# A change to a kernel

A Trainium2 kernel in raw Bass. Each change is traced through the code before it is run; then its result is given, and at the end why.

## The inputs

From the reference program:

~~~python
D_MODEL = 1024
BATCH = 1
SEQ = 512
DEPTH = 1
HEAD_DIM = 64
DIL_CONFIGS = ((128, 1), (512, 4), (2048, 16))
N_DIL_GROUPS = 3
DIL_HEADS = 4
DIL_WIDTH = DIL_HEADS * HEAD_DIM
MOBA_HEADS = 8
MOBA_WIDTH = MOBA_HEADS * HEAD_DIM
MOBA_BLOCK = 256
MOBA_TOPK = 3
MOBA_QCHUNK = 16
RMS_EPS = 1e-6
NEG_INF = -1e30
SPLIT_SIZES = (N_DIL_GROUPS * 3 * DIL_WIDTH, DIL_WIDTH, 3 * MOBA_WIDTH, MOBA_WIDTH, D_MODEL, D_MODEL)
IN_COLS = N_DIL_GROUPS * 3 * DIL_WIDTH + DIL_WIDTH + 4 * MOBA_WIDTH + 2 * D_MODEL
kernel_name = 'hybrid_dilated_moba_gated'
_drawn_inputs = setup_inputs
def setup_inputs(seed: int = 0) -> dict:
    key = jax.random.key(seed)
    ks = jax.random.split(key, 8)
    x = jax.random.normal(ks[0], (BATCH, SEQ, D_MODEL), jnp.float32)
    norm_g = 1.0 + 0.05 * jax.random.normal(ks[1], (DEPTH, D_MODEL), jnp.float32)
    w_in = jax.random.normal(ks[2], (DEPTH, D_MODEL, IN_COLS), jnp.float32) * D_MODEL ** -0.5
    b_merge = 0.1 * jax.random.normal(ks[3], (DEPTH, 2 * D_MODEL), jnp.float32)
    w_pa = jax.random.normal(ks[4], (DEPTH, DIL_WIDTH, D_MODEL), jnp.float32) * DIL_WIDTH ** -0.5
    w_pb = jax.random.normal(ks[5], (DEPTH, MOBA_WIDTH, D_MODEL), jnp.float32) * MOBA_WIDTH ** -0.5
    w_out = jax.random.normal(ks[6], (DEPTH, D_MODEL, D_MODEL), jnp.float32) * D_MODEL ** -0.5
    final_g = 1.0 + 0.05 * jax.random.normal(ks[7], (D_MODEL,), jnp.float32)
    return {'x': x, 'norm_g': norm_g, 'w_in': w_in, 'b_merge': b_merge,
            'w_pa': w_pa, 'w_pb': w_pb, 'w_out': w_out, 'final_g': final_g}
def setup_inputs(seed=0):
    import zlib
    import numpy as np
    out = dict(_drawn_inputs(seed))
    spreads = {}
    factors = {'norm_g': 3.942, 'b_merge': 8.0}
    for name, (base, spread) in spreads.items():
        noise = np.random.default_rng([zlib.crc32(name.encode()), seed]).standard_normal(out[name].shape)
        drawn = base * np.exp(spread * noise) if base else spread * noise
        out[name] = jnp.asarray(drawn.astype(out[name].dtype))
    for name, factor in factors.items():
        out[name] = (out[name] * factor).astype(out[name].dtype)
    return out
~~~

## The kernel

This version passes the check below. Parts that the changes do not touch are left out, as marked.

~~~python
from contextlib import ExitStack
import concourse.bass as bass
from concourse import mybir
import numpy as np
F32 = mybir.dt.float32
F32R = mybir.dt.float32r
I32 = mybir.dt.int32
ALU = mybir.AluOpType
ACT = mybir.ActivationFunctionType
AX = mybir.AxisListType
P = 128
SEQ = 512
# ... lines 13 to 36 left out
SLOPE = slopes(NDIL * HU) + slopes(2 * HU)
CHUNKS = []
for u, kind in enumerate(UNITS):
    q = u * 3 * UW if u < NDIL else C_B + (u - NDIL) * UW
    w = UW if u < NDIL else 2 * UW
    CHUNKS += [("k", q + w), ("q", q), ("v", q + 2 * w)] if u == 0 else [("v", q + 2 * w), ("k", q + w), ("q", q)]
CHUNKS += [("z", C_ZA), ("z", C_ZB), ("z", C_ZB + UW)]
NZ0 = 2 * 3 * NU
NR0 = NZ0 + 6
ND = D // P
CHUNKS += [("ra", C_RA), ("rb", C_RB)]
NS = 2 * len(CHUNKS)
SEVEN = [(b, c) for c in range(1, ND // 2) for b in range(2)]
NSEV = len(SEVEN)
PARTS = [part for q in range(NSEV) for part in (("y", q), ("r", q))] + [("y", d) for d in range(NSEV, ND)]
OPS = []
for kind, c in PARTS:
    OPS += [(kind, c, p) for p in range(7 if kind == "r" else 2)]
OP_OF = {op: o for o, op in enumerate(OPS)}
R_DONE = OP_OF[("r", NSEV - 1, 6)] + 1
NSLOT = 8
AHEAD = 6
LOADS = [("w", c) for c in range(len(CHUNKS))]
for part in PARTS:
    LOADS += [part]
    LOADS += [("out", 0)] if part == ("r", NSEV - 1) else []
LOADS += [("out", c) for c in (1, 2)]
OUT_QUARTERS = [(0, 0), (1, 0), (1, 1)]
SPLITS = []
for kind, c in LOADS[len(CHUNKS):]:
    if kind == "out":
        SPLITS += [("wo", 2 * c + e) for e in range(2)]
    else:
        SPLITS += [op for op in OPS if op[:2] == (kind, c)]
VLOWS = [item for item in SPLITS if item[0] == "r" and item[2] in (1, 2, 3, 5)]
SPLIT_OF = {item: m for m, item in enumerate(SPLITS)}
DUE = {}
for m in reversed(range(len(SPLITS))):
    item = SPLITS[m]
    if item[0] != "wo":
        DUE[item] = OP_OF[item] - AHEAD + (item[0] == "r" and item[2] == 3)
    elif item[1] < 2:
        DUE[item] = DUE[SPLITS[m + 1]]
    else:
        DUE[item] = len(OPS) + 10
# ... lines 82 to 88 stand in the diff
COEF_LOAD = 18
W_PLACES = [(12, 1), (13, 1), (14, 1), (15, 1), (16, 0), (16, 1), (17, 1), (18, 1), (19, 1), (20, 1), (21, 1), (22, 0)]
W_END = (22, 1)
W_KEPT = [0, 1, 3]
NWS = len(W_PLACES)
NWB = 5
THIRD_SLOTS = [14, 16, 18, 20]
W_LOADS = [9, 10, 11, 12]
ZERO_SLOT = 23
NRAW = 3
FIRST_K = 4
HALVED = 2
WARM = 14
NRING = 4
SKEW = 8
APART = 64
RING = 2 * (2 * KT_D * P + APART)
LOAD_OF = {item: n for n, item in enumerate(LOADS)}
def step_kind(n):
    return CHUNKS[n // 2][0]
def unit_step(u, kind, j):
    return 2 * [c[0] for c in CHUNKS[:3 * (u + 1)]].index(kind, 3 * u) + j
def stacks_before(n):
    return 2 * sum(1 for m in range(n) if stacks(m))
def k_stacks_before(n):
    return 2 * sum(1 for m in range(n) if stacks(m) and step_kind(m) == "k")
def q_stacks_before(n):
    return 2 * sum(1 for m in range(n) if stacks(m) and step_kind(m) == "q")
def pbank(n):
    return n % 2
def stacks(n):
    return n < 6 * NU and step_kind(n) in "kq"
def last_user(n):
    return n - 2 if n >= 2 else None
def in_residues(n):
    return n < 6 * NU and step_kind(n) == "v" and UNITS[n // 6] in (QUAD, HEX)
def residue_values_before(n):
    return sum(1 for m in range(n) if in_residues(m))
def taken_count(n):
    return sum(1 for m in range(n + 1)
               if m % 2 == n % 2 and not stacks(m) and not in_residues(m))
def fills(kind):
    if kind == FULL:
        return [(0, P * (i + 1), [(i, 0, 0, P * (i + 1))]) for i in range(TT)]
    if kind == BAND:
# ... lines 134 to 204 left out
def hybrid_layer_program(nc, x, norm_g, w_in, b_merge, w_pa, w_pb, w_out, final_g, out):
# ... lines 206 to 210 left out
    with top:
# ... lines 212 to 268 left out
        probs = sb("probs", [P, 2, 1280], F32, astack)
# ... lines 270 to 402 left out
        folded_lo = sem("folded_lo")
# ... lines 404 to 460 left out
        w_out_t = w_out.rearrange("(i k p) c -> p i k c", i=2, p=P)
        x_t = x.rearrange("b (n p) d -> p (b n) d", p=P)
        out_t = out.rearrange("b (n p) d -> p (b n) d", p=P)
        def raw_waits(item, half=0):
            if item == ("w", 0):
                return first_half_in[half], 16
            n = LOAD_OF[item]
            count = 0
            for m in range(n % NRAW, n + 1, NRAW):
                count += 0 if m == 0 else 32 if LOADS[m][0] == "y" else 16
            return raw_in[n % NRAW], count
        def splits_before(n):
            return sum({"w": 2, "r": 7, "y": 2, "out": 2}[k] for k, _ in LOADS[:n + 1])
        def lows_wait(eng, count):
            by_vector = sum(1 for item in SPLITS[:max(count - NS, 0)] if item in VLOWS)
            eng.wait_ge(lo_ready, count - by_vector)
            if by_vector:
                eng.wait_ge(lo_by_vector, by_vector)
        def split_count(item):
            return NS + SPLIT_OF[item] + 1
        def raw_half(n):
            slot = LOAD_OF[("w", n // 2)] % NRAW
            kt = KT_D
            return raw[:, slot, :].rearrange("p (k c) -> p k c", k=kt)[:, :, P * (n % 2):P * (n % 2) + P], kt
        def quarter(q, i, j):
            t = raw[:, LOAD_OF[("r", q)] % NRAW, :].rearrange("p (k c) -> p k c", k=KT_D)
            return t[:, 4 * i:4 * i + 4, P * j:P * j + P]
        def sum_bank(e):
            return ps[:, TB + e, :].rearrange("p (k c) -> p k c", k=4)
        def op_source(op):
            kind, c, p = op
            if kind == "r":
                return (quarter(c, 0, 0), sum_bank(1), sum_bank(0), sum_bank(0), quarter(c, 1, 0), sum_bank(1),
                        quarter(c, 1, 1))[p]
            t = raw[:, LOAD_OF[("y", c)] % NRAW, 0:6 * P].rearrange("p (k c) -> p k c", k=6)
            return t[:, 3 * p:3 * p + 3, :]
        def slot_of(t, o):
            kt = 4 if OPS[o][0] == "r" else 3
            at = 4 * P * (o % NSLOT)
            return t[:, at:at + kt * P].rearrange("p (k c) -> p k c", k=kt)
        def slot_free_wait(eng, o):
            if o < NSLOT:
                eng.wait_ge(projected, NS - 3 + o // 2)
            else:
                eng.wait_ge(consumed, o - NSLOT + 1)
# ... lines 506 to 511 stand in the diff
        def gate(b, c, j):
            return gate_first[:, 2 * b + j, :] if c == 0 else gates[:, 4 * (c - 1) + 2 * b + j, :]
        def merged_part(part, d):
            c, at = d // 2, 2 * (part == "hi") + d % 2
            return merged_first[:, at, :] if c == 0 else merged_rest[:, 4 * (c - 1) + at, :]
        def ring_at(n):
            return KT_D * P * (n % NRING) + APART * (n % NRING // 2) + (SKEW if step_kind(n) == "v" else 0)
        def ring(t, n, kt):
            at = ring_at(n)
            return t[:, at:at + kt * P].rearrange("p (k c) -> p k c", k=kt)
        def raw_out(m):
            t = raw[:, LOAD_OF[("out", m // 2)] % NRAW, :].rearrange("p (k c) -> p k c", k=4)
            return t[:, 2 * (m % 2):2 * (m % 2) + 2, :]
        def wo_quarter(c):
            return wo_second if c == 1 else wo_first
        def wo(part, m):
            return wo_quarter(m // 2)[:, part == "lo", 2 * (m % 2):2 * (m % 2) + 2, :]
        def wq(k, i, j):
            return wq_raw[:, k % 2, i, 512 * j:512 * j + 512]
        def merged_pair(part, c, i):
            at = 2 * (part == "hi")
            t = merged_first[:, at:at + 2, :] if c == 0 else merged_rest[:, 4 * (c - 1) + at:4 * (c - 1) + at + 2, :]
            return t[:, :, 256 * i:256 * i + 256].bitcast(F32)
        MS_BANK = [2, 4, 0, 4]
        MS_TERMS = [3, 2, 3, 2]
        MS_ORDER = [2, 0, 1, 3]
        MS_SPLIT = [2, 1, 0, 3]
        def ms_full_count(n, c, terms):
            return 2 * sum(MS_TERMS[m] for m in MS_ORDER[:MS_ORDER.index(n)]) + MS_TERMS[n] * c + terms
        def ms_split_count(n, c):
            return 2 * MS_SPLIT.index(n) + c + 1
        def ws_place(j):
            b = j % NWB
            return ws_parts[:, b - 2, :, :] if b > 1 else (ws_fifth if b else ws_fourth)[:, :, :]
        def third_place(k):
            return (third_again if k % 2 else third_parts)[:, :, :]
        def ws_stored(eng):
            for b in range(NWB):
                eng.wait_ge(ws_out[b], 16 * len(range(b, NWS, NWB)))
            for b in range(2):
                eng.wait_ge(third_out[b], 32)
        def ms_bank(n, c):
            return ps[:, MS_BANK[n] + c, :].rearrange("p (k t) -> p k t", k=2)
        def ms_part(n, part, c):
            return folded[:, n, part == "lo", 2 * c:2 * c + 2, :]
# ... lines 557 to 607 left out
        def _(sp):
# ... lines 609 to 617 left out
            def copy_keys(n):
                j = n % 2
                for e in range(2):
                    same, other = halves(e)
                    sp.wait_ge(k_low, k_stacks_before(n) + e + 1)
                    heads = KTs[:, 2 * j + e, :, :].bitcast(F32)
                    sp.dma_start(heads[other, :, :], heads[same, :, :]).then_inc(k_copied[j], 16)
            def store_fold(m):
                sp.wait_ge(folded_lo, m + 1)
# ... lines 627 to 726 left out
        def _(pool):
# ... lines 728 to 736 left out
            def lows(n):
# ... lines 738 to 743 left out
                nc.gpsimd.tensor_tensor(ring(w_lo, n, kt), src, ring(w_hi, n, kt).bitcast(F32),
                                        ALU.subtract).then_inc(lo_ready, 1)
# ... lines 746 to 770 left out
            nc.gpsimd.tensor_tensor(lo[:, low_k, :], src[:, low_k, :], hi[:, low_k, :].bitcast(F32),
                                    ALU.subtract).then_inc(first_lo, 1)
            nc.gpsimd.tensor_copy(hi[:, high_k, :], src[:, high_k, :]).then_inc(hi_ready, 1)
            pool.wait_ge(hi_ready, 1)
            nc.gpsimd.tensor_tensor(lo[:, high_k, :], src[:, high_k, :], hi[:, high_k, :].bitcast(F32),
                                    ALU.subtract).then_inc(lo_ready, 1)
# ... lines 777 to 779 left out
            def normalise(h):
                pool.wait_ge(frec_ready, h.n - NDIL * HU + 1)
                for i, (at, n) in enumerate(h.rows):
                    row = probs[:, h.n % 2, at:at + n]
# ... lines 784 to 803 left out
            def split_low(item):
                pool.wait_ge(hi_ready, split_count(item))
                if item[0] == "wo":
                    k = item[1]
                    nc.gpsimd.tensor_tensor(wo("lo", k), raw_out(k), wo("hi", k).bitcast(F32),
                                            ALU.subtract).then_inc(lo_ready, 1)
# ... lines 810 to 812 left out
                nc.gpsimd.tensor_tensor(slot_of(w_lo, o), op_source(item), slot_of(w_hi, o).bitcast(F32),
                                        ALU.subtract).then_inc(lo_ready, 1)
            def third_sum(k):
# ... lines 816 to 820 left out
                nc.gpsimd.tensor_tensor(third_full[:, :], wq(k, 1, 1), wq(k, 0, 1),
                                        ALU.subtract).then_inc(third_ready, 1)
            def third_low(k):
                pool.wait_ge(third_hi, k + 1)
                hi, lo = (third_place(k)[:, e, :] for e in range(2))
                nc.gpsimd.tensor_tensor(lo, third_full[:, :], hi.bitcast(F32), ALU.subtract).then_inc(third_lo, 1)
# ... lines 827 to 875 left out
        def _(pe):
# ... lines 877 to 898 left out
            def term(out, k, kts, wh, wl, hh, hl, hh_count=0):
                if hh_count:
                    pe.wait_ge(hT_hi_ready, hh_count)
                pe.matmul(out, wh, hh, start=(k == 0), stop=False)
                pe.matmul(out, wl, hh, start=False, stop=False)
                if hh_count:
                    pe.wait_ge(hT_lo_ready, hh_count)
                return pe.matmul(out, wh, hl, start=False, stop=(k == kts - 1))
            def step_pieces(n):
# ... lines 908 to 930 left out
                def value_rows(i, ks):
                    t = 2 * (n % 2) + i
                    for k in ks:
                        hh, hl = (h[:, k, P * t:P * t + P] for h in (hT_hi, hT_lo))
                        wh, wl = (pair_ring(w, n)[:, :, P * k:P * k + P] for w in (w_hi, w_lo))
                        o = ps[:, pbank(n), UW * i:UW * i + UW].rearrange("p (j c) -> p j c", j=2)
                        pe.matmul(o, hh, wh, start=(k == 0), stop=False)
                        pe.matmul(o, hl, wh, start=False, stop=False)
                        last = pe.matmul(o, hh, wl, start=False, stop=(k == KT_D - 1))
# ... lines 940 to 985 left out
            def turns(h, f):
# ... lines 987 to 995 left out
                for b, (i, _, at) in enumerate(h.blocks[4 * f:4 * f + 4]):
# ... lines 997 to 1000 left out
                    last = pe.transpose(ps[:, TURN_BANKS[bank], P * b:P * b + P],
                                        probs[:, h.n % 2, at:at + P], ident[:, :])
# ... lines 1003 to 1044 left out
            for s in range(NS):
                score, turn = [], []
                if s in SCORES:
                    h = HEADS[SCORES[s]]
                    score = [lambda h=h, f=f: scores(h, f) for f in range(len(h.fills))]
                if s in TURNS:
                    h = HEADS[TURNS[s]]
                    turn = [lambda h=h, f=f: turns(h, f) for f in range(h.tfills)]
                between = score[:2]
                misc = [lambda m=m, at=at: turn_misc(m, at) for m, (slot, at) in enumerate(MISC) if slot == s]
                value = [lambda: values(HEADS[VALUES[s]])] if s in VALUES else []
                between += misc + value if score else [lambda: None] * 3 * len(value) + value + misc
                between += score[2:] + turn
                if score:
                    between += [lambda: None] * (KT_D - len(between))
                pieces = step_pieces(s)
                n, m = len(pieces), len(between)
                for i, piece in enumerate(pieces):
                    piece()
                    for other in between[m * i // n:m * (i + 1) // n]:
                        other()
            def split_wait(item):
                pe.wait_ge(hi_ready, split_count(item))
                lows_wait(pe, split_count(item))
            def product(o):
                _, q, p = OPS[o]
                out = product_out(q, p)
                split_wait(OPS[o])
                g = 7 * q + p
                if g == 0:
                    proj_taken_wait(pe, NS - 2)
                elif g == 1:
                    proj_taken_wait(pe, NS - 1)
                elif g == 2:
                    pe.wait_ge(values_taken, NH)
                elif g == 3:
                    pe.wait_ge(misc_taken, len(MISC))
                    pe.wait_ge(turn_taken[2], third_begun[0])
                else:
                    pe.wait_ge(taken[(g - 4) % 7], (g - 4) // 7 + 1)
                if p in FOLDED:
                    n = FOLDED[p]
                    if q == 0:
                        pe.wait_ge(folds_in[n], 16)
                    hh, hl = (folded[:, n, e, :, :] for e in range(2))
                else:
                    hh, hl = (h_quarter(t, *{0: (0, 0), 4: (0, 1), 5: (1, 1)}[p]) for t in (hT_hi, hT_lo))
# ... lines 1092 to 1099 stand in the diff
                split_wait(OPS[o])
                if half == 0:
                    if d == 0:
                        pe.wait_ge(gated_hi, 6)
                        pe.wait_ge(gated_lo, 6)
                        pe.wait_ge(masked, _s)
                        for b in range(2):
                            pe.wait_ge(turn_taken[b], bank_turns(b, _t))
                    elif d < ND - 1:
                        pe.wait_ge(mrg_lo_ready, d)
                    else:
                        lows_wait(pe, split_count(("r", NSEV - 1, 6)))
                wh, wl = slot_of(w_hi, o), slot_of(w_lo, o)
                for e in range(3):
                    k = 3 * half + e
                    b = k >= 2
                    last = term(ps[:, ybank(d) + b, :], k - 2 * b, 4 if b else 2, wh[:, e, :], wl[:, e, :],
                                gat_hi[:, k, :], gat_lo[:, k, :])
                last.then_inc(consumed, 1)
            for o, op in enumerate(OPS):
                (product if op[0] == "r" else branches)(o)
            def out_rows(product, t, bank, at, n):
                o = ps[:, bank, 0:n]
                for k in range(4):
                    if product in (1, 2, 4):
                        i = product == 4
                        lh, ll = (merged_part(part, k + 4 * (product != 1))[:, 256 * i + P * t:256 * i + P * t + P]
                                  for part in ("hi", "lo"))
                    else:
                        m = {5: 0, 6: 1, 7: 2, 3: 3}[product]
                        lh, ll = (folded[:, m, e, k, P * t:P * t + P] for e in range(2))
                    if product in (1, 2, 3):
                        rh, rl = (wo_quarter(product - 1)[:, e, k, at:at + n] for e in range(2))
                    else:
                        rh, rl = ({5: t_one, 6: t_two, 7: t_three, 4: t_three}[product][:, k, e, at:at + n]
                                  for e in range(2))
                    pe.matmul(o, lh, rh, start=(k == 0), stop=False)
                    pe.matmul(o, lh, rl, start=False, stop=False)
                    last = pe.matmul(o, ll, rh, start=False, stop=(k == 3))
                last.then_inc(out_ready, 1)
            def out_waits(product):
                if product == 1:
                    split_wait(("wo", 1))
                    pe.wait_ge(mrg_lo_ready, 4)
                    pe.wait_ge(u_three_ready, NSEV)
                    pe.wait_ge(c11_ready, NSEV)
# ... lines 1146 to 1175 left out
        def _(act):
# ... lines 1177 to 1205 left out
            def fold_high(n):
# ... lines 1207 to 1209 left out
                nc.scalar.copy(folded_early[:, EARLY_AT[n], 0, :, :], fold_full(n)).then_inc(folded_hi, 1)
            def ws_high(j):
                if j == 0:
                    act.wait_ge(folded_lo, 4)
# ... lines 1214 to 1252 left out
            act.dma_start(vecs[0:8, :], norm_g.rearrange("l (k p) -> (l k) p", p=P)).then_inc(vec_in, 16)
            act.dma_start(vecs[8:24, :], b_merge.rearrange("l (k p) -> (l k) p", p=P)).then_inc(vec_in, 16)
            act.wait_ge(consts_ready, 1)
            nc.scalar.activation(unread[:], ident[:, 0:1], ACT.Sqrt)
            def square_rows(i, n):
                act.wait_ge(x_in[i], 16)
                nc.scalar.activation(squares[:, i, 0:n], xs[:, i, 0:n], ACT.Square,
                                     accum_out=ss[:, i:i + 1]).then_inc(squared, 1)
            def root(i):
                act.wait_ge(var_ready, i + 1)
                nc.scalar.activation(rstd[:, i:i + 1], rvar[:, i:i + 1], ACT.Sqrt).then_inc(rstd_ready, 1)
            def scale_low_half(i):
                act.wait_ge(rstd_ready, i + 1)
                half = xs[:, i, 0:D // 2]
                nc.scalar.activation(half, half, ACT.Copy, scale=rstd[:, i:i + 1]).then_inc(x_scaled_low, 1)
            for i in range(HALVED):
                square_rows(i, D)
                root(i)
            square_rows(2, D)
            root(2)
            square_rows(3, D // 2)
            scale_low_half(2)
            root(3)
            scale_low_half(3)
            act.wait_ge(gb_ready, 1)
            for k in range(KT_D):
                act.wait_ge(x_turned, k + 1)
                nc.scalar.activation(hT_hi[:, k, :], ps[:, k, :], ACT.Copy,
                                     scale=gb[:, k:k + 1]).then_inc(hT_hi_ready, 1)
            def take_step(n):
                kind = step_kind(n)
                u, j = n // 6, n % 2
                src = ps[:, pbank(n), :]
                if kind in ("k", "q", "v"):
                    act.wait_ge(projected, n + 1)
                    if kind in "kq" and u:
                        act.wait_ge(scored, before_in_place(n))
                    if kind in "kq":
                        for e in range(2):
                            same, _ = halves(e)
                            dst = KTs[same, 2 * j + e, 0, :] if kind == "k" else QTs[same, 2 * j + e, :]
                            nc.scalar.activation(residue_major(UNITS[u], dst), residue_order(UNITS[u], src[same, :]),
                                                 ACT.Copy,
                                                 scale=HD ** -0.5 if kind == "q" else 1.0).then_inc(split_hi, 1)
                    else:
                        if UNITS[u] in SPLIT:
# ... lines 1299 to 1305 stand in the diff
                            act.wait_ge(v_placed, 16 * TT * (u - 1))
                            nc.scalar.copy(V_rows[:, 2 * j:2 * j + 2, :].rearrange("p t c -> p (t c)"),
                                           src).then_inc(v_rows_ready, 1)
                elif kind == "z":
                    act.wait_ge(projected, n + 1)
                    nc.scalar.activation(zf[:, n - NZ0, :], src, ACT.Tanh, scale=0.5).then_inc(z_tanh, 1)
                elif kind in ("ra", "rb"):
                    act.wait_ge(projected, n + 1)
                    b = kind == "rb"
                    act.wait_ge(turned, _t)
                    nc.scalar.activation(gate(b, 0, j), src, ACT.Tanh, scale=0.5,
                                         bias=hbias[:, 8 * b + j:8 * b + j + 1]).then_inc(proj_taken[pbank(n)], 1)
            def take_turns(h):
                for f in range(h.tfills):
                    if h.kind == FULL:
                        act.wait_ge(turned, h.t0 + f + 1)
                        act.wait_ge(valued, h.n)
                        if h.n == NDIL * HU and f == 0:
                            ws_stored(act)
                        n = P * len(h.blocks[4 * f:4 * f + 4])
                        src, dst = ps[:, TURN_BANKS[f], 0:n], turned_columns(pT_hi, f)
                        if f == 2:
                            src = src.rearrange("p (a c) -> p a c", a=2)
                        nc.scalar.copy(dst, src).then_inc(turned_hi, 1)
                    elif h.kind == BAND:
                        act.wait_ge(turned, h.t0 + f + 1)
                        if h.n:
                            act.wait_ge(valued, h.n)
                        for at, n, to in BAND_PIECES[f]:
                            nc.scalar.copy(band_hi[:, to:to + n],
                                           ps[:, TURN_BANKS[f], at:at + n]).then_inc(turned_hi, 1)
                    elif (h.t0 + f) % 2 == 0:
                        act.wait_ge(turned, h.t0 + f + 1)
                        if h.n:
                            act.wait_ge(valued, h.n)
                        n = P * len(h.blocks[4 * f:4 * f + 4])
                        nc.scalar.copy(probsT[:, 512 * f:512 * f + n],
                                       ps[:, TB, 0:n]).then_inc(turn_taken[0], 1)
            def exps(h, between):
                for i, (at, n) in enumerate(h.rows):
                    k = [a <= i < a + c for a, c, _ in h.minima].index(True)
                    act.wait_ge(min_ready, h.m0 + k + 1)
                    row = probs[:, h.n % 2, at:at + n]
                    nc.scalar.activation(row, row, ACT.Exp, bias=nmin(h, i), scale=-1.0,
                                         accum_out=row_sum(h, i)).then_inc(exp_ready, 1)
                    if i == 1:
# ... lines 1352 to 1383 left out
            for s in range(NS):
# ... lines 1385 to 1394 left out
                if s - 1 in FOLD_SLOTS:
                    fold_high(FOLD_SLOTS.index(s - 1))
# ... lines 1397 to 1495 left out
        def _(dve):
# ... lines 1497 to 1533 left out
            for k in range(KT_D):
                dve.wait_ge(hT_hi_ready, k + 1)
                nc.vector.scalar_tensor_tensor(out=hT_lo[:, k, :], in0=ps[:, k, :], scalar=gb[:, k:k + 1],
                                               in1=hT_hi[:, k, :].bitcast(F32), op0=ALU.mult,
                                               op1=ALU.subtract).then_inc(hT_lo_ready, 1)
            def stack_parts(n):
                unit = UNITS[n // 6]
                for e in range(2):
                    same, other = halves(e)
                    src = residue_order(unit, ps[same, pbank(n), :])
                    dve.wait_ge(split_hi, stacks_before(n) + e + 1)
                    if step_kind(n) == "q":
                        hi, lo = (residue_major(unit, QTs[rows, 2 * (n % 2) + e, :]) for rows in (same, other))
                        nc.vector.scalar_tensor_tensor(out=lo, in0=src, scalar=HD ** -0.5,
                                                       in1=hi.bitcast(F32), op0=ALU.mult,
                                                       op1=ALU.subtract).then_inc(stacked, 1)
                    else:
                        hi, lo = (residue_major(unit, KTs[same, 2 * (n % 2) + e, part, :]) for part in range(2))
                        nc.vector.tensor_tensor(lo, src, hi.bitcast(F32), ALU.subtract).then_inc(k_low, 1)
            def take_step(n):
# ... lines 1554 to 1556 left out
                elif kind == "v" and UNITS[u] in SPLIT:
                    dve.wait_ge(v_split_hi, v_steps_before(n) + 1)
                    hi, lo = (split_values(u)[:, 2 * j:2 * j + 2, :, part, :] for part in range(2))
                    nc.vector.tensor_tensor(lo, ps[:, pbank(n), :].rearrange("p (t h c) -> p t h c", t=2, h=HU),
                                            hi.bitcast(F32), ALU.subtract).then_inc(proj_taken[pbank(n)], 1)
# ... lines 1562 to 1578 left out
                dve.wait_ge(misc_taken, m + 1)
                proj_taken_wait(dve, NZ0 + c)
                nc.vector.tensor_tensor(zf[:, c, :], dil_T[:, c, :], zf[:, c, :], ALU.mult).then_inc(dil_gated, 1)
            def gate_moba(c):
                dve.wait_ge(values_taken, NDIL * HU + 2 * c + 2)
                proj_taken_wait(dve, NZ0 + 2 + c)
                z = zf[:, 2 + c, :]
                nc.vector.tensor_tensor(z, o_full[:, c, :], z, ALU.mult).then_inc(moba_gated, 1)
            def recips(h):
                n = h.n - NDIL * HU
                dve.wait_ge(exp_ready, TT * (h.n + 1))
                nc.vector.reciprocal(frec[:, n, :], fsum[:, n, :]).then_inc(frec_ready, 1)
            def gated_lows(n):
                _, w, c = GATED[n]
                t = c if w == "a" else 2 + c
                dve.wait_ge(gated_hi, n + 1)
                nc.vector.tensor_tensor(gat_lo[:, t, :], zf[:, t, :], gat_hi[:, t, :].bitcast(F32),
                                        ALU.subtract).then_inc(gated_lo, 1)
            def take_turns(h):
                for f in range(h.tfills):
                    if h.kind == FULL:
                        dve.wait_ge(turned_hi, BAND_HIGHS + 3 * (h.n - NDIL * HU) + f + 1)
                        n = P * len(h.blocks[4 * f:4 * f + 4])
                        src = ps[:, TURN_BANKS[f], 0:n]
                        if f == 2:
                            src = src.rearrange("p (a c) -> p a c", a=2)
                        nc.vector.tensor_tensor(turned_columns(pT_lo, f), src,
                                                turned_columns(pT_hi, f).bitcast(F32),
                                                ALU.subtract).then_inc(turn_taken[f], 1)
                    elif h.kind == BAND:
                        dve.wait_ge(turned_hi, 3 * h.n + 2 * f + 1)
                        for at, n, to in BAND_PIECES[f]:
                            low = nc.vector.tensor_tensor(band_lo[:, to:to + n], ps[:, TURN_BANKS[f], at:at + n],
                                                          band_hi[:, to:to + n].bitcast(F32), ALU.subtract)
                        low.then_inc(turn_taken[f], 1)
                    elif (h.t0 + f) % 2 == 1:
                        dve.wait_ge(turned, h.t0 + f + 1)
                        if h.n:
                            dve.wait_ge(valued, h.n)
                        n = P * len(h.blocks[4 * f:4 * f + 4])
                        nc.vector.tensor_copy(probsT[:, 512 * f:512 * f + n],
                                              ps[:, TB + 1, 0:n]).then_inc(turn_taken[1], 1)
            def mask_fill(h, f):
                lo, hi, _ = h.fills[f]
                dve.wait_ge(scored, h.s0 + f + 1)
# ... lines 1624 to 1629 stand in the diff
                    dist = (d_quad if h.kind == QUAD else d_hex)[:, :].unsqueeze(1).broadcast_to([P, 2, P])
                    dst = dst.rearrange("p (i c) -> p i c", i=2)
                    parts = ps[:, SB + (h.s0 + f) % 2, :].rearrange("p (i a c) -> p a i c", i=2, a=2)
                    link(nc.vector.scalar_tensor_tensor(out=dst, in0=dist, scalar=SLOPE[h.n], in1=parts[:, 0, :, :],
                                                        op0=ALU.mult, op1=ALU.subtract))
                    nc.vector.tensor_tensor(dst, dst, parts[:, 1, :, :], ALU.subtract).then_inc(masked, 1)
                    return
                src = ps[:, SB + (h.s0 + f) % 2, lo:hi]
                if h.kind == FULL:
                    dist = d_full[:, 512 - hi:512]
                else:
                    dist = d_band[:, lo:hi]
                nc.vector.scalar_tensor_tensor(out=dst, in0=dist, scalar=SLOPE[h.n], in1=src, op0=ALU.mult,
                                               op1=ALU.subtract).then_inc(masked, 1)
            def min_rows(h, k):
                i, n, f = h.minima[k]
                dve.wait_ge(masked, h.s0 + f + 1)
                at, w = h.rows[i]
                src = probs[:, h.n % 2, at:at + n * w].rearrange("p (i c) -> p i c", i=n)
                nc.vector.tensor_reduce(nmin(h, i, n), src, AX.X, ALU.min).then_inc(min_ready, 1)
            def softmax_in(h, between):
                k = 0
                for f in range(len(h.fills)):
                    mask_fill(h, f)
                    if f == min(1, len(h.fills) - 1):
                        between()
                    while k < len(h.minima) and h.minima[k][2] < f:
                        min_rows(h, k)
                        k += 1
                while k < len(h.minima):
                    min_rows(h, k)
                    k += 1
            def take_values(h):
                if h.kind == BAND:
                    dve.wait_ge(o_lows_ready, lows_count(h))
                    nc.vector.tensor_tensor(band_out(h.pair)[h.part:h.part + HD, :], ps[0:HD, PVB, :],
                                            band_lows[:, :], ALU.add).then_inc(values_taken, 1)
                elif h.unit < NDIL:
                    dve.wait_ge(valued, h.n + 1)
                    nc.vector.tensor_copy(o_dil[:, h.unit, :, HD * h.local:HD * h.local + HD],
                                          ps[:, PVB, 0:UW].rearrange("p (t c) -> p t c", t=TT)
                                          ).then_inc(values_taken, 1)
                else:
                    dve.wait_ge(o_lows_ready, lows_count(h))
                    dst = o_full[h.part:h.part + HD, (h.n - NDIL * HU) // 2, :]
                    nc.vector.tensor_tensor(dst, ps[0:HD, PVB, :], o_lows[:, :], ALU.add).then_inc(values_taken, 1)
            def coef_begin():
# ... lines 1677 to 1680 left out
                nc.vector.tensor_tensor(gdif[:], gmin[:].unsqueeze(2).broadcast_to([P, NDIL * TT, NDIL, HU]),
                                        stats3[:, :, :, 0:HU], ALU.subtract).then_inc(gdif_ready, 1)
# ... lines 1683 to 1708 left out
            def merged_low(d):
                dve.wait_ge(mrg_hi_ready, d + 1)
                nc.vector.tensor_tensor(merged_part("lo", d), ps[:, ybank(d), :], merged_part("hi", d).bitcast(F32),
                                        ALU.subtract).then_inc(mrg_lo_ready, 1)
            def sum_begin(q):
                one, two = sum_bank(0), sum_bank(1)
                load_in, count = raw_waits(("r", q))
                dve.wait_ge(load_in, count)
                if q:
                    dve.wait_ge(lo_by_vector, 4 * q - 1)
                else:
                    dve.wait_ge(turn_taken[0], bank_turns(0, _t))
                nc.vector.tensor_tensor(one, quarter(q, 0, 1), quarter(q, 0, 0), ALU.subtract).then_inc(sum_ready, 1)
                dve.wait_ge(sum_ready, 4 * q + 1)
                if q:
                    dve.wait_ge(lo_by_vector, 4 * q)
                else:
                    dve.wait_ge(turn_taken[1], bank_turns(1, _t))
                nc.vector.tensor_tensor(two, quarter(q, 1, 1), one, ALU.subtract).then_inc(sum_ready, 1)
            def sum_third(q):
                dve.wait_ge(lo_by_vector, 4 * q + 2)
                nc.vector.tensor_tensor(sum_bank(0), sum_bank(1), quarter(q, 0, 0),
                                        ALU.subtract).then_inc(sum_ready, 1)
            def sum_last(q):
                dve.wait_ge(sum_ready, 4 * q + 3)
                nc.vector.tensor_tensor(sum_bank(1), quarter(q, 1, 0), sum_bank(1),
                                        ALU.subtract).then_inc(sum_ready, 1)
            def sum_low(q, p):
                item = ("r", q, p)
                dve.wait_ge(hi_ready, split_count(item))
                o = OP_OF[item]
                slot_free_wait(dve, o)
                nc.vector.tensor_tensor(slot_of(w_lo, o), op_source(item), slot_of(w_hi, o).bitcast(F32),
                                        ALU.subtract).then_inc(lo_by_vector, 1)
            def prepare(o):
                for q in range(NSEV):
                    at = o - first_due(q)
                    if at == -1:
                        sum_begin(q)
                    elif at == 2:
                        sum_low(q, 1)
                    elif at == 3:
                        sum_low(q, 2)
                        sum_third(q)
                    elif at == 4:
                        sum_last(q)
                    elif at == 5:
                        sum_low(q, 3)
                    elif at == 6:
                        sum_low(q, 5)
            def fold(n):
                hi = [h_quarter(hT_hi, i, j).bitcast(F32) for i in range(2) for j in range(2)]
                lo = [h_quarter(hT_lo, i, j).bitcast(F32) for i in range(2) for j in range(2)]
                out, other = fold_full(n), fold_full(n + 1)
                def add(a, b, op, count):
                    nc.vector.tensor_tensor(out, a, b, op).then_inc(folded_full, 1)
                    dve.wait_ge(folded_full, FOLD_COUNT[n] + count)
                if n == 0:
                    dve.wait_ge(hT_hi_ready, KT_D)
                    dve.wait_ge(hT_lo_ready, KT_D)
                    add(hi[2], hi[3], ALU.add, 1)
                    add(out, lo[2], ALU.add, 2)
                    add(out, lo[3], ALU.add, 3)
                elif n == 1:
                    add(other, hi[0], ALU.subtract, 1)
                    add(out, lo[0], ALU.subtract, 2)
                elif n == 2:
                    dve.wait_ge(folded_lo, 1)
                    add(hi[0], hi[2], ALU.subtract, 1)
                    add(out, lo[0], ALU.add, 2)
                    add(out, lo[2], ALU.subtract, 3)
                else:
                    dve.wait_ge(folded_lo, 2)
                    add(hi[1], out, ALU.subtract, 1)
                    add(out, lo[1], ALU.add, 2)
            def fold_low(n):
                hi, lo = (folded_early[:, EARLY_AT[n], e, :, :] for e in range(2))
                dve.wait_ge(folded_hi, n + 1)
                nc.vector.tensor_tensor(lo, fold_full(n), hi.bitcast(F32), ALU.subtract).then_inc(folded_lo, 1)
            def combine(o):
                _, q, p = OPS[o]
                b, c = SEVEN[q]
                left, right = gate(b, c, 0), gate(b, c, 1)
                add = nc.vector.tensor_tensor
                src = product_out(q, p)
                if p:
                    dve.wait_ge(consumed, o + 1)
                if p == 1:
                    dve.wait_ge(first_copied, q + 1)
                    if q:
                        dve.wait_ge(c12_ready, q)
                    add(u_two[:, :], first_copy[:, :], src, ALU.add).then_inc(u_two_ready, 1)
                elif p == 2:
                    if q == 0:
                        dve.wait_ge(gated_lo, 6)
                        dve.wait_ge(valued, NH)
                    dve.wait_ge(u_two_ready, q + 1)
                    add(right[:, 0:256], u_two[:, :], src, ALU.add).then_inc(u_four_ready, 1)
                elif p == 3:
                    add(u_three[:, :], u_two[:, :], src, ALU.add).then_inc(u_three_ready, 1)
                    dve.wait_ge(u_three_ready, q + 1)
                    add(right[:, 256:512], u_three[:, :], product_out(q, 2), ALU.add).then_inc(c22_ready, 1)
                elif p == 4:
                    add(left[:, 0:256], first_copy[:, :], src, ALU.add).then_inc(c11_ready, 1)
                elif p == 5:
                    add(left[:, 256:512], u_three[:, :], src, ALU.add).then_inc(c21_ready, 1)
                elif p == 6:
                    dve.wait_ge(u_four_ready, q + 1)
                    add(right[:, 0:256], right[:, 0:256], src, ALU.add).then_inc(c12_ready, 1)
            def ws_sum(j):
                k, b = j // 3, ps[:, MB, :]
                if j % 3 == 0:
                    dve.wait_ge(wq_in[k % 2], 16 * (k // 2 + 1))
                    if j:
                        dve.wait_ge(ws_lo, j)
                    nc.vector.tensor_tensor(b, wq(k, 0, 1), wq(k, 0, 0), ALU.subtract).then_inc(ws_ready, 1)
                else:
                    dve.wait_ge(ws_lo, j)
                    nc.vector.tensor_tensor(b, wq(k, 1, 1 if j % 3 == 1 else 0), b,
                                            ALU.subtract).then_inc(ws_ready, 1)
            def ws_low(j):
                dve.wait_ge(ws_hi, j + 1)
                hi, lo = (ws_place(j)[:, e, :] for e in range(2))
                nc.vector.tensor_tensor(lo, ps[:, MB, :], hi.bitcast(F32), ALU.subtract).then_inc(ws_lo, 1)
# ... lines 1833 to 1840 left out
            def merged_sum(n, c):
                bank = ms_bank(n, c)
                done = [0]
                def add(a, b, op):
                    nc.vector.tensor_tensor(bank, a, b, op).then_inc(ms_full, 1)
                    done[0] += 1
                    dve.wait_ge(ms_full, ms_full_count(n, c, done[0]))
# ... lines 1848 to 1854 left out
                elif n == 1:
                    add(ms_bank(0, c), hi[0][0], ALU.subtract)
                    add(bank, lo[0][0], ALU.subtract)
                elif n == 2:
                    dve.wait_ge(mrg_lo_ready, 4)
                    dve.wait_ge(c12_ready if c else c21_ready, NSEV)
                    add(hi[0][0], hi[1][0], ALU.subtract)
                    add(bank, lo[0][0], ALU.add)
                    add(bank, lo[1][0], ALU.subtract)
                else:
                    dve.wait_ge(ms_lo, ms_split_count(1, c))
                    add(hi[0][1], bank, ALU.subtract)
                    add(bank, lo[0][1], ALU.add)
            def merged_sum_low(n, c):
                dve.wait_ge(ms_hi, ms_split_count(n, c))
                nc.vector.tensor_tensor(ms_part(n, "lo", c), ms_bank(n, c), ms_part(n, "hi", c).bitcast(F32),
                                        ALU.subtract).then_inc(ms_lo, 1)
# ... lines 1872 to 1876 left out
            for s in range(NS):
# ... lines 1878 to 1901 left out
                if s - 1 in FOLD_SLOTS:
                    fold_low(FOLD_SLOTS.index(s - 1))
                if s in FOLD_SLOTS:
                    fold(FOLD_SLOTS.index(s))
# ... lines 1906 to 2028 left out
~~~

## The check

Each version is built for the chip and then run in the instruction-level simulator with its race detector on. The run must end, and the outputs must be finite and agree with the reference within bounds. A version can fail by a data race, a semaphore race, a deadlock, NaN or inf, wrong values, a read of memory that it has not written, or a refusal by the build. The simulator fills memory that was never written with NaN and refuses most reads of bytes that still belong to an earlier tile.

## Change 1, to the kernel above

~~~diff
--- before.py
+++ after.py
@@ -82,7 +82,7 @@
 assert all(DUE[a] <= DUE[b] for a, b in zip(SPLITS, SPLITS[1:]))
 def first_due(q):
     return OP_OF[("r", q, 0)] - AHEAD
-FOLD_SLOTS = [2, 3, 4, 10]
+FOLD_SLOTS = [2, 3, 5, 10]
 FOLD_COUNT = [0, 3, 5, 8, 10]
 FOLD_STORES = [6, 7, 8, 9]
 EARLY_AT = [0, 1, 2, 2]
@@ -506,6 +506,8 @@
         def h_quarter(t, i, j):
             return t[:, 4 * j:4 * j + 4, 256 * i:256 * i + 256]
         def fold_full(n):
+            if n == 2:
+                return probs[:, 1, 0:1024].rearrange("p (k c) -> p k c", k=4)
             return fold_two[:, :, :] if n % 2 else fold_one[:, :, :]
         def product_out(q, p):
             return ps[:, PRODUCT_BANKS[(7 * q + p) % 4], 0:256]
@@ -1092,8 +1094,8 @@
                 wh, wl = slot_of(w_hi, o), slot_of(w_lo, o)
                 for k in range(4):
                     pe.matmul(out, wh[:, k, :], hh[:, k, :], start=(k == 0), stop=False)
-                    pe.matmul(out, wh[:, k, :], hl[:, k, :], start=False, stop=False)
-                    last = pe.matmul(out, wl[:, k, :], hh[:, k, :], start=False, stop=(k == 3))
+                    pe.matmul(out, wl[:, k, :], hh[:, k, :], start=False, stop=False)
+                    last = pe.matmul(out, wh[:, k, :], hl[:, k, :], start=False, stop=(k == 3))
                 last.then_inc(consumed, 1)
             def branches(o):
                 _, d, half = OPS[o]
@@ -1299,7 +1301,7 @@
                             if u:
                                 act.wait_ge(valued, HU * (u - 1))
                             elif j:
-                                act.wait_ge(folded_lo, 3)
+                                act.wait_ge(folded_lo, 2)
                             nc.scalar.copy(split_values(u)[:, 2 * j:2 * j + 2, :, 0, :],
                                            src.rearrange("p (t h c) -> p t h c", t=2, h=HU)).then_inc(v_split_hi, 1)
                         else:
@@ -1624,6 +1626,8 @@
                 if h.n >= 2 and f == 0:
                     last = HEADS[h.n - 2]
                     dve.wait_ge(turned, last.t0 + last.tfills)
+                if h.n == 1 and f == 0:
+                    dve.wait_ge(folded_lo, 3)
                 at = pfill(h.kind, f)
                 dst = probs[:, h.n % 2, at + lo:at + hi]
                 if h.kind in RESIDUE:
~~~

### Trace

1. Hunks in order.
- `FOLD_SLOTS` becomes [2, 3, 5, 10]: the third fold, its high half and its low half move one slot later.
- `fold_full(2)` now returns `probs[:, 1, 0:1024]`, viewed as [P, 4, 256], instead of `fold_one`.
- `product` swaps the second and third matmuls of each k.
- ACT's `take_step`, unit 0 value step j = 1, waits `folded_lo` 2 instead of 3.
- `mask_fill` gains `folded_lo >= 3` for head 1, fill 0.

2. Slot arithmetic. DVE runs `fold(0)` at s = 2. At s = 3 the printed order is `fold_low(0)`, then `fold(1)`. At s = 4 comes `fold_low(1)`, at s = 5 `fold(2)`, at s = 6 `fold_low(2)`, at s = 10 `fold(3)` and at s = 11 `fold_low(3)`. ACT runs `fold_high(n)` at the slot after each fold. `FOLD_COUNT = [0, 3, 5, 8, 10]` counts adds (3, 2, 3, 2) and does not depend on the slot, so it still matches.

3. The matmul swap. For each k the terms are wh·hh, wl·hh, wh·hl. `start=(k == 0)` stays on the first, and `stop=(k == 3)` moves with the last. Both `w_hi` and `w_lo` are covered by `split_wait(OPS[o])` before the loop, and `hh`, `hl` are chosen before it too. Matmuls complete in program order, so the `consumed` increment on the last one still covers the reads of both weight slots. Only the rounding order of the sum differs. Nothing fails here.

4. Shape and legality of the new view. `probs` is [P, 2, 1280] F32; columns 0:1024 of plane 1 fit, and 4 × 256 = 1024. VectorE writes SBUF fp32 here, which is legal.

5. Does every caller of `fold_full` want the new location at index 2? The callers are `fold_high(n)`, `fold_low(n)` and `fold(n)`, the last through `out, other = fold_full(n), fold_full(n + 1)`. By hand:
- n = 0: out = `fold_one`, other = `fold_two`, unused.
- n = 1: out = `fold_two`, other = `fold_full(2)`.
- n = 2: out = `probs` plane 1; other unused.
- n = 3: out = `fold_two`; other = `fold_full(4)` = `fold_one`, unused.

So n = 1 does use it: `add(other, hi[0], ALU.subtract, 1)`. Before the change, `fold_full(2)` was `fold_one`, where fold 0 had left hi[2] + hi[3] + lo[2] + lo[3]. Fold 1 was that sum minus hi[0] and lo[0]. Now its first input is `probs[:, 1, 0:1024]`.

6. Who has written those bytes by s = 3? Fold 0 wrote `fold_one`. Fold 2 writes plane 1 only at s = 5, later on the same queue. Among the printed lines, masks write plane `h.n % 2`, so plane 1 first belongs to head 1. Head 1's first mask now waits `folded_lo >= 3`, an increment made by `fold_low(2)` at s = 6. It therefore cannot precede fold 1. `exps` and `normalise` work in place after masks. The printed lines show no earlier writer of plane 1. A writer in omitted lines could only make the contents something other than the intended fold sum.

7. Consequence. At s = 3, after fold 0, VectorE reads 1024 unwritten fp32 columns, which the simulator holds as NaN. The result lands in `fold_two`, is rounded into `folded_early` by `fold_high(1)`, and fold 3 reuses it through `add(hi[1], out, ALU.subtract, 1)`. Products with folded operands would carry it onward. Nothing in the diff redirects `other` to `fold_one`.

8. The ACT wait. For unit 0 the chunks are k, q, v, so value step j = 1 is n = 5. With `folded_lo >= 2`, folds 0 and 1 and their low halves are done; fold 2 no longer writes `fold_one`. `fold_two` is rewritten only at s = 10. The allocation that places `split_values` is left out, so what it overlays cannot be confirmed. The relaxed count does match the intended freeing of `fold_one`.

9. The new mask wait. If head 1's fill 0 stood on DVE before `fold_low(2)` at s = 6, DVE would block on its own later increment. `SCORES` and the slot-loop body are left out, so this stays open; in any case it would arise after the s = 3 read. Head 1's mask against the reads of `probs` by `fold_high(2)` and `fold_low(2)` is closed by the same wait: `fold_low(2)` itself waits `folded_hi >= 3`.

10. Weighing. The fold-1 read of plane 1 occurs on every schedule and precedes every other doubt. The forecast is a read of never-written memory, with NaN spreading as its symptom; wrong finite values would need an unseen earlier writer or reused bytes.

Verdict before the run: it reads memory that it has not written, or goes out of bounds (chance of passing: 3 in 100).

### Result

The version read memory that it had not written, or went out of bounds.

~~~text
RuntimeError: Attempt to read data for sbuf tensor probs (id: 45) accessed memory that's potentially conflicting with
  - xs (line 213, 
~~~

## Trying a fix

Step 5 found it, with steps 6 and 7: the `probs` read in the message fits `other` in fold 1, which now names plane 1. The cut message adds that those bytes conflict with `xs`, line 213. Fold 1 must take fold 0's sum from `fold_one`.

~~~diff
--- before.py
+++ after.py
@@ -1764,5 +1764,5 @@
                 hi = [h_quarter(hT_hi, i, j).bitcast(F32) for i in range(2) for j in range(2)]
                 lo = [h_quarter(hT_lo, i, j).bitcast(F32) for i in range(2) for j in range(2)]
-                out, other = fold_full(n), fold_full(n + 1)
+                out, other = fold_full(n), fold_one[:, :, :]
                 def add(a, b, op, count):
                     nc.vector.tensor_tensor(out, a, b, op).then_inc(folded_full, 1)
~~~

Only fold 1 uses `other`, and `fold_one` still holds the sum of fold 0, complete by `folded_full` 3. Fold 2 keeps its new place in plane 1 and writes it before reading it. ACT's count of `folded_lo` 2 covers fold 1's read. The open risk is head 1's mask standing on VectorE before `fold_low(2)` at slot 6, which would deadlock; `SCORES` is left out. A pass is likely. Chance of passing: 86 in 100.

The patched version passed the check.

The run confirms the repair; the patched version was not run on a chip. Fold 1 again subtracts from the fold 0 sum in `fold_one`, so the patch cures the fault. It gives up no part of the change: plane 1, slot 5 and the new waits stay. The feared deadlock of head 1's mask did not occur. No hunk was tested alone.

## Why change 1 failed

The deciding rule, that most reads of bytes still belonging to an earlier tile are refused, comes from the stated check. Before the change the odd/even rule of `fold_full` protected these lines: index 2 gave the same buffer as index 0.

A chip would be harmed too: VectorE would subtract from stale bytes in place of the fold sum, so `fold_two` and the products built on it would be wrong.

The trace in hindsight. The forecast was right. Step 5 decided it, by listing `fold_full(n + 1)` for each n; step 6 added that the printed lines show no earlier writer of plane 1. Step 7 is off: "VectorE reads 1024 unwritten fp32 columns, which the simulator holds as NaN". The message reports bytes conflicting with `xs`, and the run stops at the read. Step 10 repeats it with "NaN spreading as its symptom"; the symptom was a refused read. Its reserve, "reused bytes", named the true state of the memory, but tied it to wrong finite values and not to a refused read. Steps 8 and 9 rested on left-out lines; since the patched version keeps the `folded_lo` waits of 2 and 3 and passes, the simulator finds no race or deadlock there.

To carry over. When a helper that maps an index to a buffer gets a special case, evaluate every call with its real index, including shifted ones such as `fold_full(n + 1)`, and check that each read still names the buffer holding the value.
